# A change to a kernel

A Trainium2 kernel in raw Bass. Each change is traced through the code before it is run; then its result is given, and at the end why.

## The inputs

From the reference program:

~~~python
D_MODEL = 1024
BATCH = 1
SEQ = 256
DEPTH = 1
CHUNK = 64
Q_BLOCK = 128
HEAD_DIM = 64
D_MIX = D_MODEL
SB_HEADS = 8
SB_WIDTH = SB_HEADS * HEAD_DIM
RW_WIDTH = D_MIX - SB_WIDTH
RW_HEADS = RW_WIDTH // HEAD_DIM
DECAY_LORA = 64
AAA_LORA = 64
GATE_LORA = 128
RW_PROJ = 3 * RW_WIDTH + DECAY_LORA + AAA_LORA + GATE_LORA
PROJ_WIDTH = 3 * SB_WIDTH + RW_PROJ
D_FF = 2816
FFN_HALF = 0.5
RMS_EPS = 1e-6
LNX_EPS = 64e-5
GRID_W = 64
CTX_LEN = 256
EPS = 1e-6
N_HEADS = 8
HEAD_DIM_2 = D_MODEL // 16
QK_W = N_HEADS * 2 * HEAD_DIM_2
V_W = N_HEADS * 2 * HEAD_DIM_2
ATTN_SCALE = HEAD_DIM_2 ** -0.5
ROT_FREQS = HEAD_DIM_2 // 4
ROPE_BASE = 10000.0
LAMBDA_STD = 0.1
F_GROUPS = 4
F_GROUP_DIM = D_MODEL // 8
F_W = F_GROUPS * F_GROUP_DIM
Q_OFF = 0
K_OFF = Q_OFF + QK_W
V_OFF = K_OFF + QK_W
F_OFF = V_OFF + V_W
GA_OFF = F_OFF + F_W
GF_OFF = GA_OFF + D_MODEL
PROJ_W = GF_OFF + D_MODEL
N_GROUPS = 4
EXPERTS_PER_GROUP = 4
N_EXPERTS = N_GROUPS * EXPERTS_PER_GROUP
def setup_inputs(seed=0):
    out = dict(first_inputs(seed))
    for name, value in second_inputs(seed + 1).items():
        if name != "x":
            out[name + "_2"] = value
    return out
def setup_inputs(seed=0):
    import zlib
    import numpy as np
    out = dict(_drawn_inputs(seed))
    spreads = {}
    factors = {'sb_q_norm': 3.624,
     'sb_k_norm': 3.914,
     'rw_w2': 5.597,
     'rw_a0': 3.681,
     'rw_k_k': 4.615,
     'rw_k_a': 3.308,
     'rw_ln_w': 3.91,
     'rw_ln_b': 8.0,
     'norm_ffn2': 3.319,
     'b_mod_2': 3.524,
     'norm1_g_2': 8.0,
     'norm2_g_2': 6.545,
     'lam_q1_2': 64.0,
     'lam_k1_2': 64.0,
     'lam_q2_2': 5.192,
     'lam_k2_2': 4.702,
     'subln_g_2': 8.0,
     'b_router_group_2': 8.0,
     'b_router_expert_2': 8.0,
     'final_g_2': 8.106}
    for name, (base, spread) in spreads.items():
        noise = np.random.default_rng([zlib.crc32(name.encode()), seed]).standard_normal(out[name].shape)
        drawn = base * np.exp(spread * noise) if base else spread * noise
        out[name] = __import__('jax').numpy.asarray(drawn.astype(out[name].dtype))
    for name, factor in factors.items():
        out[name] = (out[name] * factor).astype(out[name].dtype)
    return out
~~~

## The kernel

This version passes the check below. Parts that the changes do not touch are left out, as marked.

~~~python
from contextlib import ExitStack
import numpy as np
import concourse.bass as bass
from concourse import mybir
P = 128
F32 = mybir.dt.float32
F32R = mybir.dt.float32r
U32 = mybir.dt.uint32
ACT = mybir.ActivationFunctionType
ALU = mybir.AluOpType
AX_X = mybir.AxisListType.X
T = 256
TT = T // P
D = 1024
KT = D // P
D_FF = 2816
FFC = D_FF // 256
# ... lines 18 to 29 left out
HI_RING = 3
# ... lines 31 to 116 left out
def build(nc, a, out):
    ctx = ExitStack()
    with ctx:
# ... lines 120 to 150 left out
        for group, events in shared.items():
# ... lines 152 to 155 left out
        def S(name):
            group = base.get(name, (name, 0))[0]
            if group not in sems:
                sems[group] = ctx.enter_context(nc.semaphore(group))
            return sems[group]
        def W(name, n):
            before = base.get(name, (name, 0))[1]
            return S(name), n + before if before else n
        def sb(name, shape):
            return ctx.enter_context(nc.sbuf_tensor(name, shape, F32))
# ... lines 166 to 173 left out
        hall, hall_r = with_r("hall", [P, 2, KT, T])
        gb, gb_r = with_r("gb", [P, 2, D])
        arena, arena_r = with_r("arena", [P, 27 * 1024])
        modc = sb("modc", [P, 48])
        small = sb("small", [P, 72])
        c_pad = sb("c_pad", [P, KT, 32])
        ps = ctx.enter_context(nc.psum_tensor("ps", [P, 8, 512], F32))
# ... lines 181 to 186 left out
        def A(blk, n=1024, off=0):
            return arena[:, blk * 1024 + off:blk * 1024 + off + n]
        def AR(blk, n=1024, off=0):
            return arena_r[:, blk * 1024 + off:blk * 1024 + off + n]
# ... lines 191 to 215 left out
        def n_split(n):
            return n if n < N_WIN else n - (N_FFN2 - N_WIN)
# ... lines 218 to 221 left out
        def hi_cols(n):
            return hi(n).rearrange("p (k n) -> p k n", k=KT)
        def lo_cols(n):
            return lo(n).rearrange("p (k n) -> p k n", k=KT)
# ... lines 226 to 240 left out
        N_WOUT = N_WMOD + 24
        N_FFN2 = N_WOUT + 4
        N_WIN2 = N_FFN2 + 3 * FFC
# ... lines 244 to 294 left out
        state_sum = A(23, 256, 512).rearrange("p (k n) -> p k n", k=4)
        y_rw, y_c, y_n = tiles(15), tiles(24), tiles(4)
        w_end = small[:, 0:16].rearrange("p (k c) -> p k c", k=4)
        ssum, rstd = small[:, 16:18], small[:, 18:20]
        sb_sq_q, sb_sq_k = tiles(14), tiles(3)
# ... lines 300 to 307 stand in the diff
        ga, gf = (A(j, 2048).rearrange("p (k n) -> p k n", k=8) for j in (15, 17))
        rope_raw, rope_sh = ([A(j + g, 512).rearrange("p (f n) -> p f n", f=2) for g in range(2)] for j in (19, 21))
        probs = [A(19 + j).rearrange("p (i n) -> p i n", i=2) for j in range(4)]
        att = [A(23 + j).rearrange("p (t n) -> p t n", t=TT) for j in range(2)]
        att_t = [tiles(j) for j in range(2)]
        heads = A(25, 2048).rearrange("p (h n) -> p h n", h=8)
        heads_sq, heads_rms = hall[:, 0], hall[:, 1]
        dft_mid = A(2, 2048).rearrange("p (t g n) -> p t g n", t=TT, g=4)
        four_hi, four_lo = (AR(j).rearrange("p (k n) -> p k n", k=4) for j in (13, 14))
        heads_hi, heads_lo, y_mix_hi, y_mix_lo = (AR(j, 2048).rearrange("p (k n) -> p k n", k=8)
# ... lines 318 to 321 left out
        w_route, row_f = A(9, 160).rearrange("p (k n) -> p k n", k=KT), A(9, 1044, 160)[0:1, :]
        h_sel = A(0).rearrange("p (k n) -> p k n", k=KT)
# ... lines 324 to 333 left out
        EPS_COL, LNX_COL = C("eps")[:, 0:1], C("eps")[:, 1:2]
# ... lines 335 to 345 left out
        def _(sp):
            def load(n, src, it=None, per=0):
                if n >= RING:
                    sp.wait_ge(*W("w_used", at(n - RING + 1, it, per)))
# ... lines 350 to 355 left out
            def ffn(n0, tag):
                def chunk(i, it=None):
                    load(n0 + n_gate(i), c256(tag + "_gate", at(i, it, 2)), it, 6)
                    load(n0 + n_up(i), c256(tag + "_up", at(i, it, 2)), it, 6)
                    if i >= 1:
                        load(n0 + n_down(i - 1), r256(tag + "_down", at(i - 1, it, 2)), it, 6)
                for i in range(FFN_PEEL):
                    chunk(i)
                with sp.Fori(0, FFN_LOOP) as it:
                    chunk(FFN_PEEL, it)
                    chunk(FFN_PEEL + 1, it)
                for i in range(FFN_PEEL + 2 * FFN_LOOP, FFC):
                    chunk(i)
                load(n0 + n_down(FFC - 1), r256(tag + "_down", FFC - 1))
# ... lines 370 to 374 left out
            for i in range(24):
                vec_, part = divmod(i, 4)
# ... lines 377 to 389 left out
            def expert_pair(e0, it, first=False):
                def load_expert(m, src):
                    if first and m < RING:
                        sp.wait_ge(*W("w_used", N_EXP + m - RING + 1))
# ... lines 394 to 421 left out
        def _(pool):
# ... lines 423 to 428 left out
            pool.wait_ge(*W("w_used", N_FFN1 + 3 * FFC))
# ... lines 430 to 433 left out
            for j in range(5, 10):
                pool.wait_ge(*W("win_hi", j + 1))
                pool.tensor_tensor(lo_cols(N_WIN + j), cols(N_WIN + j), win_hi(j), ALU.subtract).then_inc(
# ... lines 437 to 458 left out
        def _(pe):
            def weight(n, it=None, per=0):
                pe.wait_ge(*W(f"w_in_slot{n % RING}", at(16 * (n // RING + 1), it, 16 * per // RING)))
            def split_weight(n, it=None, per=0):
                pe.wait_ge(*W("w_lo", at(n_split(n) + 1, it, per)))
            def mm(out_, lhsT, rhs, start=True, stop=True, group=False):
                return pe.matmul(out_, lhsT, rhs, start=start, stop=stop, skip_group_check=group)
            def norm_transposes(tag, b0=0, src=None):
                for t in range(TT):
                    pe.wait_ge(*W(tag + "_scaled", t + 1))
                    for k in range(KT):
                        m = pe.transpose(ps[:, b0 + k // 2, (k % 2) * T + t * P:(k % 2) * T + (t + 1) * P],
                                         (xn if src is None else src)[:, t, k * P:(k + 1) * P], ident)
                        if t == TT - 1 and k % 2:
                            m.then_inc(S(tag + "_turned"), 1)
            def normed(tag):
                pe.wait_ge(*W(tag + "_cols_v", 4))
                pe.wait_ge(*W(tag + "_cols_a", 4))
            def mm3(out_, w, h, start=True, stop=True, group=False):
                for i, j in ((0, 0), (1, 0), (0, 1)):
                    m = pe.matmul(out_, w[i], h[j], start=start and i + j == 0, stop=stop and j == 1,
                                  skip_group_check=group)
                return m
            def ffn(n0, tag):
                def half(n, bank, it, first=False):
                    split_weight(n, it, 6)
                    for f in range(2):
                        for k in range(KT):
                            if first and f == 0:
                                pe.wait_ge(*W(tag_of_norm[tag] + "_lo", k + 1))
                            m = mm3(ps[:, bank, f * T:(f + 1) * T],
                                    [w[:, k, f * P:(f + 1) * P] for w in (hi_cols(n), lo_cols(n))],
                                    [h_hi[:, k, :], h_lo[:, k, :]], start=k == 0, stop=k == KT - 1)
                    m.then_inc(S("w_used"), 1)
                def down(i, it=None):
# ... lines 494 to 499 stand in the diff
                                    [z[:, i % 2, f, t * P:(t + 1) * P] for z in (hid_hi, hid_lo)],
                                    [w[:, f, h * 512:(h + 1) * 512] for w in (hi_rows(n), lo_rows(n))],
                                    start=i == 0 and f == 0, stop=i == FFC - 1 and f == 1, group=True)
                        if i == FFC - 1 and (f, t) == (1, 0):
                            m.then_inc(S("tile_0"), 1)
                    m.then_inc(S("w_used"), 1)
                def chunk(i, it=None):
# ... lines 507 to 512 stand in the diff
                    if i >= 1:
                        down(i - 1, it)
                for i in range(FFN_PEEL):
                    chunk(i)
                with pe.Fori(0, FFN_LOOP) as it:
                    chunk(FFN_PEEL, it)
                    chunk(FFN_PEEL + 1, it)
                for i in range(FFN_PEEL + 2 * FFN_LOOP, FFC):
                    chunk(i)
                down(FFC - 1)
            def out_rows(n0, c):
                weight(n0 + c)
                for f, t in last_first(c == 3, range(2)):
                    lhs = mix[c // 2][:, 2 * (c % 2) + f, :]
                    for h in range(2):
                        m = mm(ps[:, 4 + 2 * t + h, :], lhs[:, t * P:(t + 1) * P],
                               rows(n0 + c)[:, f, h * 512:(h + 1) * 512],
                               start=c == 0 and f == 0, stop=c == 3 and f == 1, group=True)
                    if c == 3 and (f, t) == (1, 0):
                        m.then_inc(S("tile_0"), 1)
                m.then_inc(S("w_used"), 1)
            def mod_part(i):
                vec_, part = divmod(i, 4)
# ... lines 536 to 548 left out
                m.then_inc(S("w_used"), 1)
# ... lines 550 to 563 left out
            def gate_sums(j):
                row = slice(32 * j, 32 * j + 1)
                bank = (2, 3, 0, 1)[j]
                for g in range(2):
# ... lines 568 to 570 left out
                    m = mm(ps[:, bank, g * 256:(g + 1) * 256], ones[row, :], gate_bias[row, g, :], start=False,
                           group=True)
# ... lines 573 to 670 left out
            def sb_scores(p):
# ... lines 672 to 679 left out
                for h in range(2):
                    rows_ = slice(h * HD, (h + 1) * HD)
                    m = mm(ps[:, 2 * g + h, 256:384], kn[rows_, p, P:T], q_sb[rows_, p, P:T], start=False,
                           group=True)
# ... lines 684 to 804 left out
            out_rows(N_WOUT, 2)
            pe.wait_ge(*W("mod_cols", 3))
            gate_sums(2)
            gate_sums(3)
            out_rows(N_WOUT, 3)
# ... lines 810 to 823 stand in the diff
                        for k in range(KT):
                            m = mm3(ps[:, b0 + t // 2, (t % 2) * 256:(t % 2 + 1) * 256],
                                    [z[:, t // 2, k, (t % 2) * P:(t % 2 + 1) * P] for z in (both_hi, both_lo)],
                                    [hi_cols(n)[:, k, :], lo_cols(n)[:, k, :]], start=k == 0, stop=k == KT - 1)
                else:
                    for f in range(2):
                        for k in range(KT):
                            if group == "k":
                                o = ps[:, b0 + f, part.start * T:part.stop * T]
                                h = [z[:, part, k, :] for z in (both_hi, both_lo)]
                            else:
                                o = ps[:, b0, f * T:(f + 1) * T]
# ... lines 836 to 851 stand in the diff
                pe.wait_ge(*W("roped_k", 4))
                for t in range(TT):
                    if h:
                        pe.wait_ge(*W("att_p", 2 * (2 * (h - 1) + t + 1)))
                    for i in range(2):
                        rows_ = slice(i * HD, (i + 1) * HD)
                        m = mm(ps[:, 4 + 2 * t + i, :], q_all[rows_, h, t * P:(t + 1) * P], k_all[rows_, h, :])
# ... lines 859 to 911 left out
            for c in range(2):
# ... lines 913 to 919 left out
                m.then_inc(S("w_used"), 1)
            for c in range(4):
# ... lines 922 to 930 left out
                m.then_inc(S("w_used"), 1)
# ... lines 932 to 976 left out
            def expert_weight(m, i):
                sem, before = exp_loaded(m)
# ... lines 979 to 990 left out
            with pe.Fori(0, n_r * (E // 2)) as i:
                pe.wait_ge(*W("h_sel_v", i * 4 + 4))
                pe.wait_ge(*W("h_sel_a", i * 4 + 4))
                for w in range(2):
                    for c in range(2):
# ... lines 996 to 998 left out
                        for k in range(4):
                            for e in range(2):
# ... lines 1001 to 1003 left out
                                if k == 3:
                                    m.then_inc(S("w_used"), 1)
# ... lines 1006 to 1021 left out
                for c in range(2):
# ... lines 1023 to 1025 left out
                    for f in range(2):
                        for h in range(2):
                            for e in range(2):
# ... lines 1029 to 1032 left out
                                if f == 1 and h == 1:
                                    m.then_inc(S("w_used"), 1)
# ... lines 1035 to 1040 left out
        def _(act):
            def f(out_, in_, func, **kw):
                return act.activation(out_, in_, func, **kw)
            def fetch(func):
                f(small[:, 70:71], EPS_COL, func)
            def norm(tag):
                for t in range(TT):
# ... lines 1048 to 1053 left out
                    f(rstd[:, t:t + 1], ssum[:, t:t + 1], ACT.Sqrt, scale=1.0 / D, bias=EPS_COL).then_inc(
                        S(tag + "_root"), 1)
            def norm_cols(tag, gain, shift=None, b0=0, c=1):
                for k in range(4, 8):
                    act.wait_ge(*W(tag + "_turned", k // 2 + 1))
                    f(hall[:, c, k, :], ps[:, b0 + k // 2, (k % 2) * T:(k % 2 + 1) * T], ACT.Identity,
                      scale=gain(k), bias=shift(k) if shift else 0.0).then_inc(S(tag + "_cols_a"), 1)
            def norm_cols_hi(tag, gain):
                for k in range(KT):
                    act.wait_ge(*W(tag + "_turned", k // 2 + 1))
                    f(h_hi[:, k, :], ps[:, 4 + k // 2, (k % 2) * T:(k % 2 + 1) * T], ACT.Copy,
# ... lines 1065 to 1071 stand in the diff
            act.dma_start(vec[:, :], a["vectors"]).then_inc(S("vec_in"), 16)
            act.dma_start(cst[:, 0:early], a["consts"][:, 0:early]).then_inc(S("ident_in"), 16)
            act.wait_ge(*W("ident_in", 16))
            fetch(ACT.Sqrt)
            norm("n1")
            split(N_FFN1)
# ... lines 1078 to 1080 left out
            split(N_FFN1 + 1)
            split(N_FFN1 + 2)
            c0 = VEC_AT["c_2"][0]
            f(vec[:, c0:c0 + 16], vec[:, c0:c0 + 16], ACT.Silu).then_inc(S("c_silu"), 1)
            def ffn(n0, tag):
                def chunk(i, it=None):
                    act.wait_ge(*W("w_used", at(n0 + n_gate(i) + 1, it, 6)))
                    if i >= 2:
                        act.wait_ge(*W(tag + "_hidden", at(i - 1, it, 2)))
                    f(sg[:, i % 2, :], ps[:, 2 * (i % 2), :], ACT.Silu).then_inc(S(tag + "_silu"), 1)
                    for n in ffn_chunks(i):
# ... lines 1092 to 1097 stand in the diff
                for i in range(FFN_PEEL + 2 * FFN_LOOP, FFC):
                    chunk(i)
            ffn(N_FFN1, "f1")
            def high_in(j):
                n = N_WIN + j
                act.wait_ge(*W(f"w_in_slot{n % RING}", 16 * (n // RING + 1)))
                f(win_hi(j), cols(n), ACT.Copy).then_inc(S("win_hi"), 1)
            high_in(0)
            high_in(1)
            fetch(ACT.Sqrt)
# ... lines 1108 to 1115 left out
            def copy_out(j):
                act.wait_ge(*W("w_used", N_WIN + j + 1))
                bank = ps[:, j % 4, :].rearrange("p (f n) -> p f n", f=2)
                if j < 7:
                    if j >= 2:
                        act.wait_ge(*W("shifted", j - 1))
                    elif j == 0:
# ... lines 1123 to 1128 left out
                f(o, bank, ACT.Copy).then_inc(S("win_copied"), 1)
# ... lines 1130 to 1135 left out
            for k in range(4):
                act.wait_ge(*W("lora_w", k // 2 + 1))
                f(sig_w[:, k, :], ps[:, 4 + k // 2, (k % 2) * T:(k % 2 + 1) * T], ACT.Sigmoid,
                  bias=V("rw_w0", k)).then_inc(S("sig_w"), 1)
            for k in range(4):
                act.wait_ge(*W("lora_a", k // 2 + 1))
                f(av[:, k, :], ps[:, 6 + k // 2, (k % 2) * T:(k % 2 + 1) * T], ACT.Sigmoid,
                  bias=V("rw_a0", k)).then_inc(S("sig_a"), 1)
            copy_out(2)
            act.wait_ge(*W("cum", 1))
            f(w_in_, cum, ACT.Exp, scale=-DECAY).then_inc(S("decays"), 1)
            f(w_inv, cum, ACT.Exp, scale=DECAY).then_inc(S("decays"), 1)
            act.wait_ge(*W("cum", 2))
            f(w_ex, sig_w, ACT.Exp, scale=-DECAY).then_inc(S("decays"), 1)
            act.wait_ge(*W("decays", 1))
            f(w_end, w_in_.rearrange("p k (c n) -> p k c n", n=CH)[:, :, :, CH - 1], ACT.Copy).then_inc(
# ... lines 1152 to 1156 left out
            for h in range(2):
                act.wait_ge(*W("lora_g", h + 1))
                f(g_rw[:, 2 * h:2 * h + 2, :], ps[:, 4 + h, :].rearrange("p (f n) -> p f n", f=2),
                  ACT.Copy).then_inc(S("g_copied"), 1)
# ... lines 1161 to 1163 left out
            f(sq, banks(6), ACT.Sqrt, scale=float(HD)).then_inc(S("kk_norm"), 1)
# ... lines 1165 to 1180 left out
            f(sb_sq_q, banks(4), ACT.Sqrt, bias=EPS_COL).then_inc(S("q_root"), 1)
# ... lines 1182 to 1192 left out
            for t in range(TT):
                act.wait_ge(*W("k_turned", t + 1))
                f(k_tok[:, t, :], ps[:, 6 + t, :], ACT.Copy).then_inc(S("k_tok"), 1)
# ... lines 1196 to 1200 left out
            def sb_exp(p):
# ... lines 1202 to 1210 left out
                f(sb_e[g], sb_e[g], ACT.Exp, scale=-1.0).then_inc(S("sb_exp"), 1)
            def sb_log(p):
                g = p % 2
                act.wait_ge(*W("sb_exp", p + 1))
                f(sb_e[g], sb_e[g], ACT.Ln, bias=1.0).then_inc(S("sb_ln"), 1)
# ... lines 1216 to 1219 left out
            def keep_mod(b):
                act.wait_ge(*W("w_used", N_WMOD + 8 * (b + 1)))
                f(mod_rows[:, 512 * b:512 * (b + 1)], ps[:, 6 + b % 2, :], ACT.Copy).then_inc(S("mod_kept"), 1)
# ... lines 1223 to 1237 left out
            f(kn, banks(2), ACT.Sqrt, bias=EPS_COL).then_inc(S("sbo_root"), 1)
            act.wait_ge(*W("sb_out", 4))
            for level in range(1, 6):
                for t in range(TT):
# ... lines 1242 to 1246 left out
                    f(inv_x[:, 8 * t:8 * t + 8, :], ps[:, t, :].rearrange("p (i n) -> p i n", n=CH),
                      ACT.Copy).then_inc(S("x_kept"), 1)
            keep_mod(1)
            for c in range(NCH):
# ... lines 1251 to 1253 left out
                f(rhs_z[rows_, c % 2, :], ps[rows_, 0, :], ACT.Copy).then_inc(S("rhs_kept"), 1)
                act.wait_ge(*W("rec_y", c + 1))
                f(y_rw[:, :, c * CH:(c + 1) * CH], ps[:, 2 + c % 2, 0:256].rearrange("p (k n) -> p k n", k=4),
                  ACT.Copy).then_inc(S("y_kept"), 1)
# ... lines 1258 to 1262 left out
            f(y_n, banks(2), ACT.Sqrt, bias=LNX_COL).then_inc(S("y_root"), 1)
            for t in range(TT):
                act.dma_start(ctx_x[:, t, :], a["ctx_2"][t * P:(t + 1) * P, :]).then_inc(S(f"ctx_in{t}"), 16)
            for n in range(HI_RING):
                split(N_FFN2 + n)
            act.wait_ge(*W("gates_summed", 4))
            for j in range(4):
                f(gb[:, :, 256 * j:256 * (j + 1)], ps[:, (2, 3, 0, 1)[j], :].rearrange("p (g n) -> p g n", g=2),
                  ACT.Copy).then_inc(S("gates_kept"), 1)
            norm("n3")
            norm_cols_hi("n3", lambda k: V("norm_ffn2", k))
            for t in range(TT):
                act.wait_ge(*W(f"ctx_in{t}", 16))
                f(A(23 + t), ctx_x[:, t, :], ACT.Square, accum_out=small[:, 22 + t:23 + t]).then_inc(S("ctx_ss"), 1)
# ... lines 1277 to 1304 stand in the diff
                        act.wait_ge(*W("roped", j - 1))
                    f(rope_raw[j % 2], ps[:, b0:b0 + 2, T:2 * T] if j < 4 else halves(b0),
                      ACT.Copy).then_inc(S("w2_copied"), 1)
                elif j < 12:
                    f(v_all[:, :, (j - 8) * 256:(j - 7) * 256], banks(b0), ACT.Copy).then_inc(S("w2_copied"), 1)
                else:
                    o = f_t if j < 14 else ga if j < 18 else gf
                    first = 2 * ((j - 12) % 2 if j < 14 else (j - 14) % 4)
                    f(o[:, first:first + 2, :], halves(b0), ACT.Copy).then_inc(S("w2_copied"), 1)
                if j + HI_RING < 22:
                    if j + HI_RING == 14:
                        act.wait_ge(*W("roped", 8))
                    split(N_WIN2 + j + HI_RING)
            def attend(h):
                for t in range(TT):
# ... lines 1320 to 1323 left out
                    for i in range(2):
                        f(probs[n % 4][:, i, :], ps[:, 4 + 2 * t + i, :], ACT.Exp, scale=HD ** -0.5,
                          bias=small[:, 28 + 2 * t + i:29 + 2 * t + i],
                          accum_out=small[:, 36 + 2 * (n % 4) + i:37 + 2 * (n % 4) + i]).then_inc(S("att_p"), 1)
            def keep_head(h):
                act.wait_ge(*W("att_o", h + 1))
                f(heads[:, h, :], ps[:, 1, 0:T], ACT.Copy).then_inc(S("heads_kept"), 1)
# ... lines 1331 to 1335 left out
            for h in range(8):
# ... lines 1337 to 1340 left out
                for t in range(TT):
# ... lines 1342 to 1344 left out
                    f(att_t[h % 2][:, :, t * P:(t + 1) * P], ps[:, 2 + t, :].rearrange("p (k n) -> p k n", k=4),
                      ACT.Copy).then_inc(S("att_t"), 1)
# ... lines 1347 to 1354 left out
            for j in range(4):
                act.wait_ge(*W("heads_ss", j + 1))
                f(heads_rms[:, 2 * j:2 * j + 2, :], halves(4 + j), ACT.Sqrt, scale=1.0 / P,
                  bias=EPS_COL).then_inc(S("heads_root"), 1)
            act.wait_ge(*W("att_turned", 16))
            for t in range(TT):
                for g in range(2):
                    act.wait_ge(*W("dft_1", 2 * t + g + 1))
                    f(dft_mid[:, t, 2 * g:2 * g + 2, :], halves(2 * t + g), ACT.Copy).then_inc(S("dft_mid"), 1)
            for g in range(2):
# ... lines 1365 to 1367 left out
                f(four_t[:, 2 * g:2 * g + 2, :], halves(g), ACT.Copy).then_inc(S("four_t"), 1)
                act.wait_ge(*W("four_t", g + 1))
                f(four_hi[:, 2 * g:2 * g + 2, :], four_t[:, 2 * g:2 * g + 2, :], ACT.Copy).then_inc(S("four_hi"), 1)
# ... lines 1371 to 1374 left out
            for n in range(N_AO, N_O2):
                split(n)
                if n == N_AO:
                    for j in range(2):
                        s4 = slice(4 * j, 4 * j + 4)
                        act.wait_ge(*W("heads_normed", j + 1))
                        f(heads_hi[:, s4, :], heads[:, s4, :], ACT.Copy).then_inc(S("heads_hi"), 1)
            for c in range(4):
# ... lines 1383 to 1385 left out
                f(y_mix_hi[:, s2, :], y_mix[:, s2, :], ACT.Copy).then_inc(S("y_mix_hi"), 1)
# ... lines 1387 to 1398 left out
            def select():
                for k in range(4, 8):
                    f(h_sel[:, k, :], ps[:, 3, (k - 4) * P:(k - 3) * P], ACT.Identity, scale=mod(3, k),
                      bias=mod(2, k)).then_inc(S("h_sel_a"), 1)
            act.wait_ge(*W("gathered", 3))
            select()
            with act.Fori(0, n_r * (E // 2)) as i:
                act.wait_ge(*W("w_used", i * 12 + (N_EXP + 4)))
                f(by_twos(hs, "f p"), by_twos(ps[:, 0, :], "p f"), ACT.Silu).then_inc(S("hs_silu"), 1)
                act.wait_ge(*W("w_used", i * 12 + (N_EXP + 8)))
# ... lines 1409 to 1411 left out
                f(hs_t, ps[:, 0, :].rearrange("p (k n) -> p k n", k=4), ACT.Copy).then_inc(S("hs_t"), 1)
                act.wait_ge(*W("w_used", i * 12 + (N_EXP + 12)))
                f(y_e[:, 0:512], ps[:, 2, :], ACT.Copy).then_inc(S("y_kept_a"), 1)
            fetch(ACT.Sqrt)
            for t in range(TT):
# ... lines 1417 to 1419 left out
                f(rstd[:, t:t + 1], ssum[:, t:t + 1], ACT.Sqrt, scale=1.0 / D, bias=EPS_COL).then_inc(
                    S("n6_root"), 1)
        @block.vector
        def _(v):
# ... lines 1424 to 1428 left out
            stt, ts, tt = v.scalar_tensor_tensor, v.tensor_scalar, v.tensor_tensor
            def norm_rows(tag):
                for t in range(TT):
                    v.wait_ge(*W(tag + "_root", t + 1))
                    link(v.reciprocal(rstd[:, t:t + 1], rstd[:, t:t + 1]))
                    o, src = xn[:, t, :], x[:, t, :]
                    if tag == "n5":
                        o = o.rearrange("q (c k p) -> q c k p", c=2, k=4)
                        src = src.rearrange("q (c p k) -> q c k p", c=2, k=4)
                    ts(o, src, rstd[:, t:t + 1], None, ALU.mult).then_inc(S(tag + "_scaled"), 1)
            def split(n, it=None, per=0):
                v.wait_ge(*W("w_hi", at(n_split(n) + 1, it, per)))
                tt(lo(n), slot(n), hi(n), ALU.subtract).then_inc(S("w_lo"), 1)
            def norm_cols_lo(tag, gain):
                for k in range(KT):
                    v.wait_ge(*W(tag + "_hi", (k // 2 + 1) * 2))
                    stt(h_lo[:, k, :], ps[:, 4 + k // 2, (k % 2) * T:(k % 2 + 1) * T], gain(k), h_hi[:, k, :],
                        ALU.mult, ALU.subtract).then_inc(S(tag + "_lo"), 1)
            def norm_cols(tag, gain, shift=None, b0=0, c=1):
                for k in range(4):
                    v.wait_ge(*W(tag + "_turned", k // 2 + 1))
                    src = ps[:, b0 + k // 2, (k % 2) * T:(k % 2 + 1) * T]
                    o = hall[:, c, k, :]
                    if shift:
                        m = ts(o, src, gain(k), shift(k), ALU.mult, ALU.add)
                    else:
                        m = ts(o, src, gain(k), None, ALU.mult)
                    m.then_inc(S(tag + "_cols_v"), 1)
            def add_rows(tag, used, scale):
                tile_0_of = {"x1_done": 1, "x2_done": 2, "x3_done": 3}
                for t in range(TT):
                    v.wait_ge(*(W("w_used", used) if t else W("tile_0", tile_0_of[tag])))
                    for h in range(2):
                        s = slice(h * 512, (h + 1) * 512)
                        stt(x[:, t, s], ps[:, 4 + 2 * t + h, :], scale, x[:, t, s], ALU.mult, ALU.add).then_inc(
                            S(tag), 1)
            def ffn(n0, tag):
                def chunk(i, it=None):
                    ahead = [n0 + n + HI_RING for n in ffn_chunks(i)]
                    for n in ahead[:1]:
                        split(n, it, 6)
                    v.wait_ge(*W("w_used", at(n0 + n_up(i) + 1, it, 6)))
                    v.wait_ge(*W(tag + "_silu", at(i + 1, it, 2)))
                    if i >= 2:
                        v.wait_ge(*W("w_used", at(n0 + n_down(i - 2) + 1, it, 6)))
                    h, h_high, h_low = (m[:, i % 2, :, :] for m in (hid, hid_hi, hid_lo))
                    tt(h, sg[:, i % 2, :].rearrange("p (f n) -> p f n", f=2),
                       ps[:, 2 * (i % 2) + 1, :].rearrange("p (f n) -> p f n", f=2), ALU.mult).then_inc(
                        S(tag + "_prod"), 1)
                    v.wait_ge(*W(tag + "_prod", at(i + 1, it, 2)))
                    v.tensor_copy(h_high, h).then_inc(S(tag + "_hid_hi"), 1)
                    v.wait_ge(*W(tag + "_hid_hi", at(i + 1, it, 2)))
                    tt(h_low, h, h_high, ALU.subtract).then_inc(S(tag + "_hidden"), 1)
                    for n in ahead[1:]:
# ... lines 1483 to 1488 stand in the diff
                for i in range(FFN_PEEL + 2 * FFN_LOOP, FFC):
                    chunk(i)
            norm_rows("n1")
            split(N_FFN1)
            norm_cols_lo("n1", lambda k: V("norm_ffn1", k))
            split(N_FFN1 + 1)
            split(N_FFN1 + 2)
            ffn(N_FFN1, "f1")
            def mod_columns():
                for q, r, j, gain in ((0, 0, 0, None), (0, 1, 4, None), (1, 0, 1, "norm1_g_2"),
                                      (1, 1, 5, "norm1_g_2"), (2, 0, 2, None), (3, 0, 3, "norm2_g_2")):
                    at_b = VEC_AT["b_mod_2"][0] + 8 * MOD_VECTORS[q]
                    c_ = modc[:, 8 * j:8 * j + 8]
                    if q < 2:
# ... lines 1503 to 1505 left out
                        m = tt(two(c_), turned, two(vec[:, at_b:at_b + 8]), ALU.add)
                    else:
                        for h in range(2):
                            half_ = slice(h * HD, (h + 1) * HD)
# ... lines 1510 to 1512 left out
                            m = tt(two(c_[half_]), turned, two(vec[half_, at_b:at_b + 8]), ALU.add)
                    if gain:
                        g0 = VEC_AT[gain][0]
                        link(m)
                        stt(c_, c_, 1.0, vec[:, g0:g0 + 8], ALU.add, ALU.mult).then_inc(S("mod_cols"), 1)
            def low_in(j):
                n = N_WIN + j
                v.wait_ge(*W("win_hi", j + 1))
                tt(lo_cols(n), slot(n).rearrange("p (k n) -> p k n", k=KT), win_hi(j), ALU.subtract).then_inc(S("win_lo_v"), 1)
# ... lines 1522 to 1527 left out
            ts(small[:, 20:21], V("sb_q_norm"), 0.125, None, ALU.mult).then_inc(S("q_gain"), 1)
# ... lines 1529 to 1548 left out
            v.tensor_tensor_scan(cum.rearrange("p k n -> p (k n)"), r_scan, sig_w.rearrange("p k n -> p (k n)"),
                                 0.0, ALU.mult, ALU.add).then_inc(S("cum"), 1)
            v.wait_ge(*W("cum", 1))
            tt(sig_w, cum, sig_w, ALU.subtract).then_inc(S("cum"), 1)
            shift(2)
            v.wait_ge(*W("shifted", 3))
            for k in range(4):
                ts(kk[:, k, :], xk[:, k, :], V("rw_k_k", k), None, ALU.mult).then_inc(S("kk_raw"), 1)
# ... lines 1557 to 1604 left out
            for sem, ab, rb, b0 in (("gram_b", ab_t, rb_t, 0), ("gram_k", ak_t, rk_t, 4)):
                for j in range(4):
                    v.wait_ge(*W(sem, j + 1))
                    src = ps[:, b0 + j, :].rearrange("p (i w n) -> p i w n", w=2, n=CH)
                    for w, o, mask in ((0, ab, "strict"), (1, rb, "incl")):
                        tt(o[:, 4 * j:4 * j + 4, :], src[:, :, w, :],
                           C(mask).unsqueeze(1).broadcast_to([P, 4, CH]), ALU.mult).then_inc(S(sem + "_masked"), 1)
# ... lines 1612 to 1617 left out
            def sb_exponent(p):
# ... lines 1619 to 1622 left out
                stt(sb_att[g], ps[:, 2 * g:2 * g + 2, 0:384], 0.0, both("causal_add"), ALU.min,
                    ALU.add).then_inc(S("sb_expo"), 1)
# ... lines 1625 to 1634 left out
            for t in range(TT):
                s8 = slice(8 * t, 8 * t + 8)
                v.wait_ge(*W("inv_x", t + 1))
                tt(inv_t[:, s8, :], inv_t[:, s8, :], ps[:, t, :].rearrange("p (i n) -> p i n", n=CH),
                   ALU.add).then_inc(S("t_added"), 1)
                tt(inv_tt[:, s8, :], inv_tt[:, s8, :], level_a[0][:, s8, :], ALU.add).then_inc(S("tt_added"), 1)
            for level in range(1, 6):
                for t in range(TT):
                    i = 2 * level + t
                    s8 = slice(8 * t, 8 * t + 8)
                    if level < 5:
                        v.wait_ge(*W("inv_t", i - 1))
                        cols = blocks_of_8(inv_t[:, s8, :], level, 0)
                        tt(cols, cols, ps[:, 2, 0:256].rearrange("p (i b n) -> p i b n", i=8, n=2 ** level),
                           ALU.add).then_inc(S("t_added"), 1)
                    v.wait_ge(*W("inv_tt", i - 1))
                    cols = blocks_of_8(inv_tt[:, s8, :], level, 1)
                    tt(cols, cols, ps[:, 3, 0:256].rearrange("p (i b n) -> p i b n", i=8, n=2 ** level),
                       ALU.add).then_inc(S("tt_added"), 1)
# ... lines 1654 to 1667 left out
            for j in range(2):
                v.wait_ge(*W("y_mean", j + 1))
                tt(y_c[:, 2 * j:2 * j + 2, :], y_rw[:, 2 * j:2 * j + 2, :],
                   ps[:, j, :].rearrange("p (f n) -> p f n", f=2), ALU.subtract).then_inc(S("y_centred"), 1)
            for k in range(4):
                m = ts(bonus[:, k, :], bonus[:, k, :], V("rw_ln_b", k), None, ALU.add)
# ... lines 1674 to 1683 left out
            tt(mix[1], y_n, bonus, ALU.add).then_inc(S("rw_out"), 1)
            v.wait_ge(*W("mod_turned", 1))
            mod_columns()
            for n in range(HI_RING):
                split(N_FFN2 + n)
            add_rows("x2_done", N_WOUT + 4, 1.0)
            norm_rows("n3")
            norm_cols_lo("n3", lambda k: V("norm_ffn2", k))
            for t in range(TT):
                v.wait_ge(*W("ctx_root", t + 1))
# ... lines 1694 to 1718 stand in the diff
                if j:
                    split(N_WIN2 + j + 2)
                g = j % 2
                v.wait_ge(*W("w2_copied", j + 1))
                link(v.stream_shuffle(rope_sh[g], rope_raw[g], swap))
                tt(rope_sh[g], rope_sh[g], wide("sin"), ALU.mult).then_inc(S("rope_part"), 1)
                tt(rope_raw[g], rope_raw[g], wide("cos"), ALU.mult).then_inc(S("rope_part"), 1)
                v.wait_ge(*W("rope_part", 2 * j + 2))
                if j < 4:
                    tt(k_all[:, 2 * j:2 * j + 2, T:2 * T], rope_raw[g], rope_sh[g], ALU.add).then_inc(
# ... lines 1729 to 1731 left out
                else:
                    tt(q_all[:, 2 * (j - 4):2 * (j - 4) + 2, :], rope_raw[g], rope_sh[g], ALU.add).then_inc(
# ... lines 1734 to 1736 left out
            for j in range(10, 22):
                split(N_WIN2 + j)
            def row_max(n):
# ... lines 1740 to 1743 left out
                ts(small[:, 28 + 2 * t:30 + 2 * t], mx, -HD ** -0.5, None, ALU.mult).then_inc(S("att_max"), 1)
            def combine(n):
# ... lines 1746 to 1755 left out
                stt(o, probs[n % 4][:, 1, :], s_[:, 1:2], o, ALU.mult, ALU.add).then_inc(S("att_a"), 1)
# ... lines 1757 to 1770 left out
            def four_rest(g):
                v.wait_ge(*W("four_hi", g + 1))
                tt(four_lo[:, 2 * g:2 * g + 2, :], four_t[:, 2 * g:2 * g + 2, :], four_hi[:, 2 * g:2 * g + 2, :],
                   ALU.subtract).then_inc(S("four_lo"), 1)
# ... lines 1775 to 1782 left out
            for j in range(2):
# ... lines 1784 to 1791 left out
                tt(heads_lo[:, s4, :], ho, heads_hi[:, s4, :], ALU.subtract).then_inc(S("heads_lo"), 1)
            v.wait_ge(*W("gates_sig", 2))
            for c in range(2):
                v.wait_ge(*W("w_used", N_FO + c + 1))
# ... lines 1796 to 1939 left out
~~~

## The check

Each version is built for the chip and then run in the instruction-level simulator with its race detector on. The run must end, and the outputs must be finite and agree with the reference within bounds. A version can fail by a data race, a semaphore race, a deadlock, NaN or inf, wrong values, a read of memory that it has not written, or a refusal by the build. The simulator fills memory that was never written with NaN and refuses most reads of bytes that still belong to an earlier tile. The race detector takes semaphore waits and drains, with what follows from them, as order. Queue order serves between TensorE's matmuls and transposes, except in the row-tile case below; on another engine it does not order a compute instruction's write after an earlier compute instruction's read, whatever the distance. It also counts as data races, when nothing orders them, two engines on one PSUM bank and 32-partition quadrant, reads included; two matmuls from different row tiles of one tiling mode into one bank and quadrant; and two Pool instructions in which different Q7 cores both read or both write the same 16 partitions, the cores being counted from each operand's start partition. A wait on an engine's compute instruction covers its earlier compute instructions. Most reads of SBUF or PSUM bytes last written under another tensor's name are refused, padding included.

## Change 1, to the kernel above

~~~diff
--- before.py
+++ after.py
@@ -300,8 +300,9 @@
         small_w = {"w2": A(16, 512), "a2": A(16, 512), "g2": A(16, 512, 512)}
         r_scan = A(14)
         ctx_x = A(0, 2048).rearrange("p (t n) -> p t n", t=TT)
-        both_hi, both_lo = AR(23, 4096).rearrange("p (c k n) -> p c k n", c=2, k=KT), hall_r
-        q_all = A(2, 2048).rearrange("p (h n) -> p h n", h=8)
+        both_hi, both_lo = (AR(j, 4096).rearrange("p (c k n) -> p c k n", c=2, k=KT) for j in (23, 2))
+        ctx_h = A(2, 2048).rearrange("p (k n) -> p k n", k=KT)
+        q_all = hall[:, 1]
         k_all = A(6, 4096).rearrange("p (h n) -> p h n", h=8)
         v_all = A(10, 4096).rearrange("p (t n) -> p t n", t=4)
         f_t, four_t = tiles(14), tiles(14)
@@ -494,6 +495,8 @@
                     n = n0 + n_down(i)
                     split_weight(n, it, 6)
                     pe.wait_ge(*W(tag + "_hidden", at(i + 1, it, 2)))
+                    if i == 0 and tag == "f2":
+                        normed("ctx")
                     for f, t in last_first(i == FFC - 1, range(2)):
                         for h in range(2):
                             m = mm3(ps[:, 4 + 2 * t + h, :],
@@ -507,6 +510,8 @@
                     if i >= 2:
                         pe.wait_ge(*W(tag + "_silu", at(i - 1, it, 2)))
                     half(n0 + n_gate(i), 2 * (i % 2), it, i == 0)
+                    if i == 0 and tag == "f2":
+                        norm_transposes("ctx", 4, ctx_x)
                     if i >= 2:
                         pe.wait_ge(*W(tag + "_hidden", at(i - 1, it, 2)))
                     half(n0 + n_up(i), 2 * (i % 2) + 1, it)
@@ -810,14 +815,16 @@
             norm_transposes("n3", 4)
             pe.wait_ge(*W("gates_kept", 4))
             ffn(N_FFN2, "f2")
-            pe.wait_ge(*W("ctx_scaled", 2))
-            pe.wait_ge(*W("f2_hidden", FFC))
-            norm_transposes("ctx", 0, ctx_x)
             def product(j, group, part=slice(0, 2)):
                 n = N_WIN2 + j
                 split_weight(n)
-                if j >= 2:
+                if part.stop == 1:
+                    if j == 2:
+                        pe.wait_ge(*W("ctx_copied", 1))
+                elif j >= 2:
                     pe.wait_ge(*W("w2_copied", j - 1))
+                if j == 3:
+                    pe.wait_ge(*W("ctx_copied", 2))
                 b0 = 2 * (j % 2)
                 if group == "v":
                     for t in range(4):
@@ -836,16 +843,16 @@
                                 h = [z[:, 1, k, :] for z in (both_hi, both_lo)]
                             m = mm3(o, [w[:, k, f * P:(f + 1) * P] for w in (hi_cols(n), lo_cols(n))], h,
                                     start=k == 0, stop=k == KT - 1)
-                if part.stop == 2:
-                    m.then_inc(S("w_used"), 1)
+                m.then_inc(S("w_used" if part.stop == 2 else "ctx_part"), 1)
             pe.wait_ge(*W("ctx_lo", 1))
-            for j in range(2):
-                product(j, "k", slice(0, 1))
+            product(0, "k", slice(0, 1))
             norm_transposes("n4", 4)
+            product(1, "k", slice(0, 1))
+            product(2, "k", slice(0, 1))
             pe.wait_ge(*W("n4_lo", 1))
-            for j in range(2):
+            for j in range(3):
                 product(j, "k", slice(1, 2))
-            for j in range(2, 22):
+            for j in range(3, 22):
                 product(j, "k" if j < 4 else "q" if j < 8 else "v" if j < 12 else "f")
             def scores(h):
                 pe.wait_ge(*W("roped_q", 4))
@@ -1065,7 +1072,7 @@
                       scale=gain(k)).then_inc(S(tag + "_hi"), 1)
             def split(n, it=None, per=0):
                 act.wait_ge(*W(f"w_in_slot{n % RING}", at(16 * (n // RING + 1), it, 16 * per // RING)))
-                if n_split(n) >= HI_RING and not N_FFN2 <= n < N_FFN2 + HI_RING:
+                if n_split(n) >= HI_RING and not N_FFN2 <= n < N_FFN2 + HI_RING and n != N_WIN2 + 2:
                     act.wait_ge(*W("w_used", at(n - HI_RING + 1, it, per)))
                 f(hi(n), slot(n), ACT.Copy).then_inc(S("w_hi"), 1)
             early = CONSTS["ident"][1] + CONSTS["eps"][1]
@@ -1092,6 +1099,8 @@
                         split(n0 + n + HI_RING, it, 6)
                 for i in range(FFN_PEEL):
                     chunk(i)
+                    if i == 0 and tag == "f2":
+                        ctx_columns()
                 with act.Fori(0, FFN_LOOP) as it:
                     chunk(FFN_PEEL, it)
                     chunk(FFN_PEEL + 1, it)
@@ -1277,28 +1286,38 @@
                 act.wait_ge(*W("ctx_ss", t + 1))
                 f(small[:, 24 + t:25 + t], small[:, 22 + t:23 + t], ACT.Sqrt, scale=1.0 / D,
                   bias=EPS_COL).then_inc(S("ctx_root"), 1)
-            ffn(N_FFN2, "f2")
-            fetch(ACT.Sqrt)
             def mod(j, k):
                 return modc[:, 8 * j + k:8 * j + k + 1]
-            def high(c, tag):
-                act.wait_ge(*W(tag + "_cols_v", 4))
-                act.wait_ge(*W(tag + "_cols_a", 4))
-                f(both_hi[:, c], hall[:, c], ACT.Copy).then_inc(S(tag + "_high"), 1)
-            split(N_WIN2)
-            act.wait_ge(*W("mod_cols", 3))
-            norm_cols("ctx", lambda k: mod(5, k), lambda k: mod(4, k), 0, 0)
-            high(0, "ctx")
-            split(N_WIN2 + 1)
+            def ctx_columns():
+                act.wait_ge(*W("mod_cols", 3))
+                act.wait_ge(*W("ctx_turned", 4))
+                for k in range(4, 8):
+                    f(ctx_h[:, k, :], ps[:, 4 + k // 2, (k % 2) * T:(k % 2 + 1) * T], ACT.Identity,
+                      scale=mod(5, k), bias=mod(4, k)).then_inc(S("ctx_cols_a"), 1)
+                act.wait_ge(*W("ctx_cols_v", 4))
+                act.wait_ge(*W("ctx_cols_a", 4))
+                f(both_hi[:, 0], ctx_h, ACT.Copy).then_inc(S("ctx_high"), 1)
+            def ctx_keys(j):
+                act.wait_ge(*W("ctx_part", j + 1))
+                f(k_all[:, 2 * j:2 * j + 2, 0:T], ps[:, 2 * (j % 2):2 * (j % 2) + 2, 0:T], ACT.Copy).then_inc(
+                    S("ctx_copied"), 1)
+            ffn(N_FFN2, "f2")
+            for n in range(HI_RING):
+                split(N_WIN2 + n)
+            fetch(ACT.Sqrt)
             norm("n4")
-            split(N_WIN2 + 2)
+            ctx_keys(0)
             norm_cols("n4", lambda k: mod(1, k), lambda k: mod(0, k), 4)
-            high(1, "n4")
+            act.wait_ge(*W("n4_cols_v", 4))
+            act.wait_ge(*W("n4_cols_a", 4))
+            f(both_hi[:, 1], hall[:, 1], ACT.Copy).then_inc(S("n4_high"), 1)
+            ctx_keys(1)
+            ctx_keys(2)
             halves = lambda b: ps[:, b, :].rearrange("p (f n) -> p f n", f=2)
             for j in range(22):
                 act.wait_ge(*W("w_used", N_WIN2 + j + 1))
                 b0 = 2 * (j % 2)
-                if j < 4:
+                if j == 3:
                     f(k_all[:, 2 * j:2 * j + 2, 0:T], ps[:, b0:b0 + 2, 0:T], ACT.Copy)
                 if j < 8:
                     if j >= 2:
@@ -1483,6 +1502,8 @@
                         split(n, it, 6)
                 for i in range(FFN_PEEL):
                     chunk(i)
+                    if i == 0 and tag == "f2":
+                        ctx_columns()
                 with v.Fori(0, FFN_LOOP) as it:
                     chunk(FFN_PEEL, it)
                     chunk(FFN_PEEL + 1, it)
@@ -1694,25 +1715,28 @@
                 link(v.reciprocal(small[:, 24 + t:25 + t], small[:, 24 + t:25 + t]))
                 ts(ctx_x[:, t, :], ctx_x[:, t, :], small[:, 24 + t:25 + t], None, ALU.mult).then_inc(
                     S("ctx_scaled"), 1)
+            def mod(j, k):
+                return modc[:, 8 * j + k:8 * j + k + 1]
+            def ctx_columns():
+                v.wait_ge(*W("mod_cols", 3))
+                v.wait_ge(*W("ctx_turned", 4))
+                for k in range(4):
+                    ts(ctx_h[:, k, :], ps[:, 4 + k // 2, (k % 2) * T:(k % 2 + 1) * T], mod(5, k), mod(4, k), ALU.mult,
+                       ALU.add).then_inc(S("ctx_cols_v"), 1)
+                v.wait_ge(*W("ctx_high", 1))
+                tt(both_lo[:, 0], ctx_h, both_hi[:, 0], ALU.subtract).then_inc(S("ctx_lo"), 1)
             ffn(N_FFN2, "f2")
             split(N_WIN2)
+            split(N_WIN2 + 1)
             add_rows("x3_done", N_FFN2 + 3 * FFC, 0.5)
-            def mod(j, k):
-                return modc[:, 8 * j + k:8 * j + k + 1]
+            norm_rows("n4")
+            split(N_WIN2 + 2)
+            norm_cols("n4", lambda k: mod(1, k), lambda k: mod(0, k), 4)
+            v.wait_ge(*W("n4_high", 1))
+            tt(both_lo[:, 1], hall[:, 1], both_hi[:, 1], ALU.subtract).then_inc(S("n4_lo"), 1)
             l0 = VEC_AT["lam_q1_2"][0]
             tt(small[:, 34:36], vec[:, l0:l0 + 2], vec[:, l0 + 2:l0 + 4], ALU.mult).then_inc(S("lam_prod"), 1)
             ts(small[:, 44:45], V("subln_g_2"), 1.0 - LAM_INIT, None, ALU.mult).then_inc(S("head_gain"), 1)
-            v.wait_ge(*W("mod_cols", 3))
-            def low(c, tag):
-                v.wait_ge(*W(tag + "_high", 1))
-                tt(both_lo[:, c], hall[:, c], both_hi[:, c], ALU.subtract).then_inc(S(tag + "_lo"), 1)
-            norm_cols("ctx", lambda k: mod(5, k), lambda k: mod(4, k), 0, 0)
-            low(0, "ctx")
-            split(N_WIN2 + 1)
-            norm_rows("n4")
-            split(N_WIN2 + 2)
-            norm_cols("n4", lambda k: mod(1, k), lambda k: mod(0, k), 4)
-            low(1, "n4")
             swap = list(range(16, 32)) + list(range(16))
             wide = lambda name: C(name).unsqueeze(1).broadcast_to([P, 2, T])
             for j in range(8):
~~~

### Trace

1. Hunks in order.
- Tiles: `both_lo` moves from `hall_r` to arena blocks 2-5, new `ctx_h` is blocks 2-3, `q_all` moves to `hall[:, 1]`.
- PE `down`: `normed("ctx")` at i=0 of f2. PE `chunk`: ctx transposes into banks 4-7 after gate 0.
- PE after FFN2: the old ctx transposes and their waits go. `product` gets waits on `ctx_copied`, and part 0 increments `ctx_part`. Three part-0 products replace two, with the n4 transposes after the first.
- ACT `split`: no `w_used` wait for `N_WIN2 + 2`.
- ACT: `ctx_columns` after chunk 0, three splits after the FFN, and `ctx_keys(0..2)` copying banks into `k_all`. The loop copies ctx keys only for j == 3.
- VectorE: `ctx_columns` after chunk 0; n4 work and splits reordered.

2. Are banks 4-7 free for the ctx transposes? `half(..., i == 0)` waits for `n3_lo` up to 8 during gate 0. Each `n3_lo` follows VectorE's read of the bank, and VectorE waits first for `n3_hi`, ACT's read. The transposes come after that half, so both readers are done. `ctx_scaled` 1 and 2 come from before VectorE's `ffn`.

3. Does `down(0)` overwrite them too early? ACT reads banks 6-7 and increments `ctx_cols_a` four times; VectorE reads banks 4-5 and increments `ctx_cols_v` four times. `normed("ctx")` waits for 4 and 4 ahead of the first down matmul. That closes it.

4. Can chunk 0 deadlock? The pre-split weights are gate 0, up 0 and gate 1. The splits ahead in chunk 0 are offsets 3 and 4, namely up 1 and down 0, and they precede `ctx_columns` on ACT. PE reaches gate 0, the transposes and up 0 without any result of `ctx_columns`. ACT then waits for `ctx_cols_v` 4, which VectorE issues before it waits for `ctx_high`. `down(0)` waits for the columns, and the columns do not wait for `down(0)`. There is no cycle.

5. `ctx_h` and `both_lo[:, 0]` are the same blocks. Is ACT's read of `ctx_h` finished before VectorE overwrites it? `tt(both_lo[:, 0], ctx_h, both_hi[:, 0], ...)` comes after `ctx_high` 1, ACT's completed copy, and otherwise works in place at equal indices. VectorE reads ACT's half of `ctx_h` after that same wait. Its own half was written before ACT waited for `ctx_cols_v` 4, so it is covered too. The tile addresses of `sg`, `hid` and `xn` are left out, so an overlap with blocks 2-5, 6-8 or 23-24 cannot be judged.

6. `q_all` in `hall[:, 1]`: ACT and VectorE read n4's columns there. VectorE writes `q_all` from j=4, after `w2_copied` 5. That count comes after PE's `w_used` for those products, which come after `n4_lo`, which comes after `n4_high`. Both readers are ordered before the write. `heads_rms` later overwrites it from ACT, after ACT has taken every head's scores in `attend`.

7. ACT `split(N_WIN2 + 2)` without its wait: the previous user of a three-deep ring would be `N_WIN2 - 1`, the last down. Does something else order it? ACT still waits for `w_in_slot`, and the load waits for `w_used` n - RING + 1. With RING = 3 this is exactly `w_used` = N_WIN2, and the removed wait is implied. With RING = 6 it would not be. The line that sets RING and the body of `hi` are left out. The loop step 6 needs RING to divide 6, and the old code split `N_WIN2 + 2` before any `w_used` of WIN2, so RING is at least 3. This place stays undecided.

8. Product counts: `w_used` increments only for part.stop == 2, that is j = 0, 1, 2 in part 1 and j = 3..21 in full, 22 in all. `ctx_part` reaches 3. The waits for `N_WIN2 + j + 1` still match.

9. PSUM banks of the products, by hand. `o = ps[:, b0 + f, part.start * T:part.stop * T]` with `b0 = 2 * (j % 2)`.
- part 0, j=0: banks 0-1, columns 0:256, `ctx_part` = 1.
- n4 transposes: banks 4-7.
- part 0, j=1: banks 2-3, `ctx_part` = 2.
- part 0, j=2: waits for `ctx_copied` 1, so `ctx_keys(0)` has read banks 0-1; writes banks 0-1, columns 0:256; `ctx_part` = 3.
- Then `pe.wait_ge(*W("n4_lo", 1))`.
- part 1, j=0: banks 0-1, columns 256:512.
- part 1, j=1: banks 2-3, columns 256:512.

10. Are the ACT reads of those banks finished by part 1? ACT's order is `ctx_keys(0)`, `norm_cols("n4")`, the copy with `n4_high`, `ctx_keys(1)`, `ctx_keys(2)`. `ctx_keys(2)` reads `ps[:, 0:2, 0:T]` and `ctx_keys(1)` reads `ps[:, 2:4, 0:T]`. `n4_lo` follows VectorE's wait for `n4_high` 1, and that ACT instruction stands ahead of both copies. So `n4_lo` says nothing about `ctx_keys(1)` or `ctx_keys(2)`.

11. Does `product` itself wait? For j=0 and j=1 with part.stop == 2, the first branch fails, `elif j >= 2` fails and `if j == 3` fails. Only `split_weight(n)` remains, and `w_lo` for those weights was produced before n4's columns. Earlier PE waits reached only `ctx_copied` 1. The first covering wait is `w2_copied` 1 at part 1, j=2, which comes later. Nothing orders part 1, j=0 (PE write, banks 0-1) with `ctx_keys(2)` (ACT read, banks 0-1), nor part 1, j=1 with `ctx_keys(1)` on banks 2-3.

12. Do different columns save it? The Trainium skill, on PSUM, says that two engines on one bank and quadrant collide whatever the address, and that a colliding read may return wrong data. The check counts it as a data race. The columns are disjoint and `first_mm` clears bits, not data, so the simulator's values would remain right; the fault is the missing order.

13. Ctx columns for j=3: `product(3, ...)` waits for `ctx_copied` 2 and `w2_copied` 2, so banks 2-3 are free, and the loop copies its ctx half at j == 3. This closes.

14. Weighing: no printed wait orders the ACT reads in `ctx_keys(1)` and `ctx_keys(2)` with PE's part 1 writes, and this holds on every schedule. The `hi` ring slot in step 7 is only possible, and would be the same kind of fault. No deadlock or wrong value was found in the printed lines. The forecast is that the race detector reports a PSUM bank conflict between the part 1 products and the ctx key copies.

Verdict before the run: it fails with a data race (chance of passing: 4 in 100).

### Result

The version failed with a data race.

~~~text
PsumBankConflict: PSUM bank conflict (core 0): Activation READ(ps) and the earlier PE WRITE(ps) both use PSUM bank 0, partitions 0-31, and nothing orders them: the earlier instruction is PE instruction #4655 and engine Activation is only synchronized with PE instructions through #4636.
Prior Instruction I-4693 :  PE Matmult out=[dt.float32@ps_set+256:[[4096, 128], [1, 256]]] in=[dt.float32r@arena_r_52_set+27136:[[27648, 128], [1, 256]], dt.float32r@arena_r_52_set+18944:[[27648, 128], [1, 128]]] start_tensor_calc=False stop_tensor_calc=False tile_size=(128, 128) tile_position=(0, 0) 
Current Instruction I-7433 : ACT Activation wait:S[ctx_part]>=3 out=[dt.float32@arena_set+8192:[[27648, 128], [512, 2], [1, 256]]] in=[dt.float32@ps_set:[[4096, 128], [512, 2], [1, 256]], 0, 1, 0] func=ActivationFunctionType.Copy  update:S[ctx_copied]++1
~~~

## Trying a fix

Steps 10 and 11 found it: `ctx_keys(2)`, waiting for `ctx_part` 3, knows PE through #4636, while PE #4655 of part 1, j=0 already writes bank 0. PE needs `ctx_copied` 3 before part 1; that one wait also covers `ctx_keys(1)` and banks 2-3.

~~~diff
--- before.py
+++ after.py
@@ -851,4 +851,5 @@
             product(2, "k", slice(0, 1))
             pe.wait_ge(*W("n4_lo", 1))
+            pe.wait_ge(*W("ctx_copied", 3))
             for j in range(3):
                 product(j, "k", slice(1, 2))
~~~

The third `ctx_copied` follows all three ACT reads, so no part 1 write can overlap them. ACT reaches `ctx_keys(2)` needing only `ctx_part` 3 and n4's columns, all issued by PE before the new wait, so no cycle forms. Counts stay unchanged. The dropped `w_used` wait in step 7 remains a smaller risk, as do tile overlaps on left-out lines; the run passed that split without a report. Chance of passing: 88 in 100.

The patched version passed the check.

The run confirms that PE's wait for `ctx_copied` 3 closes the reported conflict; the patched version was not run on a chip. It cures the fault and gives up only part 1's start during the ctx copies. It leaves `ctx_copied` 2 at j=3 redundant. The forecast's "all issued by PE" is false: n4's columns also need VectorE's `n4_cols_v` 4. No cycle forms all the same, because VectorE raises that count before `n4_lo`, which PE awaits ahead of the new wait. Step 7 was not tested alone.

## Why change 1 failed

The deciding rule is in the check: two engines on one PSUM bank and 32-partition quadrant count as a data race when nothing orders them, reads included; the Trainium skill's PSUM page gives the chip's side: two engines on one bank and quadrant at the same time collide even at disjoint columns, and status 1004 results. Before the change, ACT copied both column halves only after part 1 had raised `w_used`, so no ACT read stood between the parts. A chip would be harmed whenever the two overlap; nothing prevents that.

The trace in hindsight. Steps 10 and 11 decided it and hold. The companion pair in banks 2-3 has the same missing order; the message does not name it, and the patched version's one wait covers it too. Step 7 rested on left-out lines for RING and `hi`. The patched version keeps `split(N_WIN2 + 2)` without the `w_used` wait, so the simulator has no objection to it; the chip is not thereby shown safe. The overlap doubt of step 5 over `sg`, `hid` and `xn` closes in the same limited way.

To carry over. When a matrix product is cut into passes that fill different columns of one PSUM bank and quadrant, find what orders each later pass with another engine's read of an earlier pass: either the pass waits for that read, or, as before the change, the read waits for the pass. A semaphore raised through an instruction issued ahead of that read does not cover it.
